# A change to a kernel

A Trainium2 kernel in Tile. Each change is traced through the code before it is run; then its result is given, and at the end why.

## The inputs

From the reference program:

~~~python
D_MODEL = 1024
BATCH = 1
SEQ = 1024
DEPTH = 1
CHUNK = 64
HEAD_DIM = 64
CONV_GROUPS = 8
CONV_DIM = CONV_GROUPS * HEAD_DIM
RWKV_HEADS = 8
RWKV_DIM = RWKV_HEADS * HEAD_DIM
MIX_DIM = CONV_DIM + RWKV_DIM
CONV_K = 3
DECAY_RANK = 64
ICLR_RANK = 64
GATE_RANK = 160
D_FF = 2816
RWKV_COLS = 3 * RWKV_DIM + DECAY_RANK + ICLR_RANK + GATE_RANK
IN_COLS = 3 * CONV_DIM + RWKV_COLS
RMS_EPS = 1e-6
GN_EPS = HEAD_DIM * 1e-5
PLE_DIM = 256
SWA_HEADS = 8
SWA_KV_HEADS = 2
SWA_GROUP = SWA_HEADS // SWA_KV_HEADS
WINDOW = 128
SWA_BLOCK = WINDOW
FOX_HEADS = 8
FOX_BLOCK = 128
D_FF_2 = 4 * D_MODEL
N_BRANCH = 2
SWA_Q = SWA_HEADS * HEAD_DIM
SWA_KV = SWA_KV_HEADS * HEAD_DIM
FOX_W = FOX_HEADS * HEAD_DIM
GATE_W = N_BRANCH * D_MODEL
SPLIT_POINTS = tuple(np.cumsum([SWA_Q, SWA_KV, SWA_KV, FOX_W, FOX_W, FOX_W, FOX_HEADS]).tolist())
D_IN = SPLIT_POINTS[-1] + GATE_W
_drawn_inputs = setup_inputs
def setup_inputs(seed=0):
    out = dict(first_inputs(seed))
    for name, value in second_inputs(seed + 1).items():
        if name != "x":
            out[name + "_2"] = value
    return out
def setup_inputs(seed=0):
    import zlib
    import numpy as np
    out = dict(_drawn_inputs(seed))
    spreads = {}
    factors = {'w2': 3.13,
     'a0': 3.302,
     'k_k': 5.714,
     'k_a': 5.447,
     'lnx_w': 5.952,
     'lnx_b': 8.0,
     'post_mix_g': 3.338,
     'pre_ffn_g': 3.315,
     'ffn_conv_b': 5.706,
     'post_ffn_g': 4.714,
     'g_mix_2': 8.0,
     'swa_sinks_2': 8.0,
     'g_mlp_2': 4.219,
     'g_ple_2': 8.0,
     'g_final_2': 2.878}
    for name, (base, spread) in spreads.items():
        noise = np.random.default_rng([zlib.crc32(name.encode()), seed]).standard_normal(out[name].shape)
        drawn = base * np.exp(spread * noise) if base else spread * noise
        out[name] = __import__('jax').numpy.asarray(drawn.astype(out[name].dtype))
    for name, factor in factors.items():
        out[name] = (out[name] * factor).astype(out[name].dtype)
    return out
~~~

## The kernel

This version passes the check below. Parts that the changes do not touch are left out, as marked.

~~~python
import math
from contextlib import ExitStack
import numpy as np
import concourse.bass as bass
import concourse.tile as tile
from concourse import mybir
from concourse.masks import make_identity
from concourse._compat import with_exitstack
F32 = mybir.dt.float32
F32R = mybir.dt.float32r
AF = mybir.ActivationFunctionType
ALU = mybir.AluOpType
AX = mybir.AxisListType
PSUM = bass.MemoryType.PSUM
D = 1024
NB = 8
H = 512
DC = math.exp(-0.5)
NEG = -1.0e30
CH1 = (5, 5, 4, 4, 4)
CH2 = (5, 5, 5, 5, 4, 4, 4)
BUFS = dict(am=2, q=10, t=32, nt=5, tp=14, tg=4, tr=1, mt=1, pr=1, nm=1, hst=1, xs=2, hw=2, wc=4, cd=2, sm=10, m4=4, edge=12)
PBUFS = dict(mm=3, sp=2, sc=2, sy=1)
class VecMap:
    def __init__(self, table):
        self.n, self.at = 0, {}
        for name, cols in table:
            self.at[name] = self.n
            self.n += cols
VM = VecMap((
    ("pre_mix_g", 8), ("conv_a_w", 12), ("shift_mu", 15), ("w0", 4), ("a0", 4), ("k_k", 4), ("k_a", 4),
    ("r_k", 4), ("lnx_w", 4), ("lnx_b", 4), ("post_mix_g", 8), ("pre_ffn_g", 8), ("ffn_conv_w", 132),
    ("ffn_conv_b", 44), ("post_ffn_g", 8), ("g_mix_2", 8), ("b_forget_2", 1), ("g_mlp_2", 8),
    ("g_ple_2", 8), ("g_final_2", 8),
))
class Tiles:
    def __init__(self, pool, bufs):
        self.pool, self.bufs = pool, bufs
    def __call__(self, tag, shape, dt=F32, name=None):
        return self.pool.tile(shape, dt, tag=tag, name=name or tag, bufs=self.bufs[tag])
class Kernel:
    def __init__(self, ctx, tc, vec):
        nc = self.nc = tc.nc
        e = ctx.enter_context
        c = self.const = e(tc.tile_pool(name="const", bufs=1))
        self.wp = e(tc.tile_pool(name="wp", bufs=2))
        self.tiny_pool = e(tc.tile_pool(name="tiny", bufs=2))
        self.a = Tiles(e(tc.tile_pool(name="act", bufs=1)), BUFS)
        self.p = Tiles(e(tc.tile_pool(name="psum", bufs=1, space=PSUM)), PBUFS)
        self.dp = e(tc.tile_pool(name="dram", bufs=1, space=bass.MemoryType.DRAM))
        self.vec = c.tile([128, VM.n], F32, name="vec")
        nc.sync.dma_start(out=self.vec, in_=vec)
        self.ident = c.tile([128, 128], F32, name="ident")
        make_identity(nc, self.ident)
        self.ones = c.tile([128, 128], F32R, name="ones_r")
        nc.vector.tensor_scalar(out=self.ones, in0=self.ident, scalar1=0.0, scalar2=1.0, op0=ALU.mult, op1=ALU.add)
    def t(self, name, dt=F32, tag="nt"):
        return self.a(tag, [128, H], dt, name)
    def q(self, name, dt=F32, shape=(128, 1024)):
        return self.a("q", list(shape), dt, name)
    def ps(self, tag, shape=(128, H), name=None):
        return self.p(tag, list(shape), F32, name or "ps_" + tag)
    def pair(self, tag="t", name="pr"):
        if tag == "q":
            x = self.q(name + "q", F32R, (128, 2, H))
            return x[:, 0], x[:, 1]
        return self.t(name + "h", F32R, tag), self.t(name + "l", F32R, tag)
    def dram(self, name, blocks):
        return self.dp.tile([blocks, 128, 1024], F32, name=name)
    def vc(self, name, i):
        c = VM.at[name] + i
        return self.vec[:, c:c + 1]
    def load(self, src, hf, name="ld", tag="nt"):
        x = self.t(name, tag=tag)
        self.nc.sync.dma_start(out=x, in_=src[:, hs(hf)])
        return x
    def split(self, src, pair):
        self.nc.scalar.copy(out=pair[0], in_=src)
        self.nc.vector.tensor_tensor(out=pair[1], in0=src, in1=pair[0], op=ALU.subtract)
    def load_w(self, wd, m, kb=8, cols=128):
        nc = self.nc
        raw = self.wp.tile([128, kb, cols], F32, tag="wr", name="wr")
        hi = self.wp.tile([128, kb, cols], F32R, tag="wh", name="wh")
        lo = self.wp.tile([128, kb, cols], F32R, tag="wl", name="wl")
        nc.sync.dma_start(out=raw, in_=wd[m])
        nc.scalar.copy(out=hi, in_=raw)
        nc.vector.tensor_tensor(out=lo, in0=raw, in1=hi, op=ALU.subtract)
        return hi, lo
    def mm3(self, w, x, hf, kb, cols=128, c0=0, n=H):
        ps = self.ps("mm")[:cols, :n]
        for j in range(kb):
            xh, xl = x[j][hf]
            for i, (a, b) in enumerate(((w[0], xh), (w[0], xl), (w[1], xh))):
                self.nc.tensor.matmul(
                    ps, lhsT=a[:, j, :cols], rhs=b[:, c0:c0 + n],
                    start=j == 0 and i == 0, stop=j == kb - 1 and i == 2)
        return ps
    def dense(self, wd, m, x, kb=8, halves=(0, 1), cols=128):
        w = self.load_w(wd, m, kb, cols)
        for hf in halves:
            yield hf, self.mm3(w, x, hf, kb, cols)
    def newton_rsqrt(self, v, q, th):
        nc = self.nc
        s, y, u = [self.tiny_pool.tile([128, 16], F32, tag=f"{th}{i}", name=f"tiny{i}")[:, :q] for i in range(1, 4)]
        nc.scalar.activation(out=s, in_=v, func=AF.Sqrt)
        nc.vector.reciprocal(y, s)
        nc.vector.tensor_tensor(out=u, in0=y, in1=y, op=ALU.mult)
        nc.vector.tensor_tensor(out=u, in0=u, in1=v, op=ALU.mult)
        nc.vector.tensor_scalar(out=u, in0=u, scalar1=-0.5, scalar2=1.5, op0=ALU.mult, op1=ALU.add)
        nc.vector.tensor_tensor(out=y, in0=y, in1=u, op=ALU.mult)
        return y
    def bcast_rsqrt(self, src, scale, add, op1=ALU.add, tag="nt"):
        nc = self.nc
        n = src.shape[-1]
        q = n // 32
        r = self.t("rs", tag=tag)[:, :n]
        nc.vector.transpose(out=r, in_=src)
        v = self.tiny_pool.tile([128, 16], F32, tag=tag + "0", name="tiny0")[:, :q]
        nc.vector.tensor_scalar(
            out=v, in0=r.rearrange("p (a b) -> p a b", b=32)[:, :, 0:1].rearrange("p a b -> p (a b)"),
            scalar1=scale, scalar2=add, op0=ALU.mult, op1=op1)
        y = self.newton_rsqrt(v, q, tag)
        nc.vector.transpose(
            out=r.rearrange("p (a b) -> p a b", b=32),
            in_=y.rearrange("p (a b) -> p a b", b=1).to_broadcast([128, q, 32]))
        return r
    def part_sum(self, x, lhs, tag="nt", ptag="sp"):
        n = x.shape[-1]
        pr = self.t("smh", F32R, tag)[:, :n], self.t("sml", F32R, tag)[:, :n]
        self.split(x, pr)
        ps = self.ps(ptag)[:, :n]
        self.nc.tensor.matmul(ps, lhsT=lhs, rhs=pr[0], start=True, stop=False)
        self.nc.tensor.matmul(ps, lhsT=lhs, rhs=pr[1], start=False, stop=True)
        return ps
    def rstd(self, srcs):
        nc = self.nc
        n = srcs[0].shape[-1]
        acc = None
        for s in srcs:
            sq = self.t("sq")[:, :n]
            nc.scalar.activation(out=sq, in_=s, func=AF.Square)
            if acc is not None:
                nc.vector.tensor_tensor(out=sq, in0=acc, in1=sq, op=ALU.add)
            acc = sq
        return self.bcast_rsqrt(self.part_sum(acc, self.ones), 1.0 / D, 1e-6)
    def norm_to(self, src, gname):
        nc = self.nc
        r = self.rstd(src)
        out = []
        for j in range(NB):
            x = self.t("xn")
            nc.vector.scalar_tensor_tensor(
                out=x, in0=src[j], scalar=self.vc(gname, j), in1=r, op0=ALU.mult, op1=ALU.mult)
            pr = self.pair(name="x")
            self.split(x, pr)
            out.append(pr)
        return out
    def norm_add(self, src, gname, res_d, hf):
        nc = self.nc
        r = self.rstd(src)
        for j in range(NB):
            x = self.load(res_d[j], hf, "res")
            nc.vector.scalar_tensor_tensor(
                out=src[j], in0=src[j], scalar=self.vc(gname, j), in1=r, op0=ALU.mult, op1=ALU.mult)
            nc.vector.tensor_tensor(out=src[j], in0=src[j], in1=x, op=ALU.add)
    def spill(self, src, dst, hf):
        for j in range(NB):
            self.nc.scalar.dma_start(out=dst[j][:, hs(hf)], in_=src[j])
    def load_pairs(self, srcs, hf, name="y", tag="t", tmp="nt"):
        out = []
        for s in srcs:
            x = self.load(s, hf, tag=tmp)
            pr = self.pair(tag, name)
            self.split(x, pr)
            out.append(pr)
        return out
def hs(hf):
    return slice(H * hf, H * hf + H)
def halves(x0, x1):
    return [list(p) for p in zip(x0, x1)]
def one(x, hf):
    return [{hf: p} for p in x]
class Mixer:
    def __init__(self, k, a, ya_d, yb_d):
        self.k, self.w, self.ya_d, self.yb_d = k, a, ya_d, yb_d
        nc = k.nc
        c = k.const
        self.d = {n: k.dram("d_" + n, 4) for n in ("sig", "aa", "g", "k", "r", "v")}
        self.d_l = k.dp.tile([8, 2, 16, 32, 32], F32, name="d_l")
        self.d_m = k.dp.tile([8, 2, 16, 8, 4, 32], F32, name="d_m")
        self.d_n = k.dp.tile([8, 4, 32, 32, 8], F32, name="d_n")
        self.hst = {}
        self.omu = c.tile([128, 15], F32, name="omu")
        self.oka = c.tile([128, 4], F32, name="oka")
        for t, n, name in ((self.omu, 15, "shift_mu"), (self.oka, 4, "k_a")):
            v = k.vec[:, VM.at[name]:VM.at[name] + n]
            nc.vector.tensor_scalar(out=t, in0=v, scalar1=-1.0, scalar2=1.0, op0=ALU.mult, op1=ALU.add)
        bo = k.t("bo")[:, 0:128]
        nc.vector.memset(bo, 0.0)
        nc.vector.memset(bo[0:64, 0:64], 1.0)
        nc.vector.memset(bo[64:128, 64:128], 1.0)
        self.bone = c.tile([128, 128], F32R, name="bone")
        nc.vector.tensor_copy(self.bone, bo)
        self.cmask = c.tile([128, H], F32, name="cmask")
        nc.vector.memset(self.cmask, 1.0)
        nc.vector.memset(self.cmask[:, 0:449:64], 0.0)
        self.amask = c.tile([128, 128], F32, name="amask")
        nc.gpsimd.memset(self.amask, 1.0)
        for p in (0, 64):
            for c0, base in ((0, -1), (64, 0)):
                blk = self.amask[p:p + 64, c0:c0 + 64]
                nc.gpsimd.affine_select(
                    out=blk, in_=blk, pattern=[[1, 64]], compare_op=ALU.is_ge, fill=0.0, base=base,
                    channel_multiplier=-1)
    def mix(self, blocks, mc, rows=128, tag="nt"):
        k = self.k
        nc = k.nc
        prev = None
        mu = k.vc("shift_mu", mc)[:rows]
        for hf, ps in blocks:
            o = k.t("mix", tag=tag)
            nc.scalar.activation(out=o[:rows], in_=ps, func=AF.Copy, scale=self.omu[:rows, mc:mc + 1])
            nc.vector.scalar_tensor_tensor(
                out=o[:rows, 1:], in0=ps[:, :-1], scalar=mu, in1=o[:rows, 1:], op0=ALU.mult, op1=ALU.add)
            if prev is not None:
                nc.vector.scalar_tensor_tensor(
                    out=o[:rows, 0:1], in0=prev, scalar=mu, in1=o[:rows, 0:1], op0=ALU.mult, op1=ALU.add)
            else:
                prev = k.a("m4", [128, 1], name="edge")[:rows]
                nc.scalar.copy(out=prev, in_=ps[:, H - 1:H])
            yield hf, o
    def low_rank(self, j, hf, name, terms, func, bias=None):
        k = self.k
        nc = k.nc
        ps = k.ps("mm", name="psl")
        for i, (w, x) in enumerate(terms):
            nc.tensor.matmul(ps, lhsT=w[:, 128 * j:128 * j + 128], rhs=x, start=i == 0, stop=i == len(terms) - 1)
        o = k.t("lo")
        if bias is not None:
            nc.scalar.activation(out=o, in_=ps, func=func, bias=k.vc(bias, j))
        else:
            nc.scalar.copy(out=o, in_=ps)
        nc.scalar.dma_start(out=self.d[name][j][:, hs(hf)], in_=o)
    def decay_rate(self, xn):
        k = self.k
        nc = k.nc
        w = k.t("wa_w", tag="tp")
        nc.sync.dma_start(out=w, in_=self.w["w2a2"])
        for hf, x in self.mix(k.dense(self.w["w_in1"], 24, xn), 12):
            nc.scalar.activation(out=x[0:64], in_=x[0:64], func=AF.Tanh)
            for j in range(4):
                self.low_rank(j, hf, "sig", [(w[0:64], x[0:64])], AF.Sigmoid, "w0")
                self.low_rank(j, hf, "aa", [(w[64:128], x[64:128])], AF.Sigmoid, "a0")
    def gate(self, xn):
        k = self.k
        nc = k.nc
        w = [k.t(n, tag="tg") for n in ("g2a_w", "g2b_w")]
        nc.sync.dma_start(out=w[0], in_=self.w["g2a"])
        nc.sync.dma_start(out=w[1][:32], in_=self.w["g2b"])
        g0 = {}
        for hf, x in self.mix(k.dense(self.w["w_in1"], 25, xn), 13, tag="tg"):
            nc.scalar.activation(out=x, in_=x, func=AF.Sigmoid)
            g0[hf] = x
        for hf, x in self.mix(k.dense(self.w["w_in1t"], 0, xn, cols=32), 14, rows=32):
            nc.scalar.activation(out=x[:32], in_=x[:32], func=AF.Sigmoid)
            for j in range(4):
                self.low_rank(j, hf, "g", [(w[0], g0[hf]), (w[1][:32], x[:32])], None)
    def krv(self, j, xn):
        for n, b in (("k", 1), ("r", 0), ("v", 2)):
            for hf, t in self.mix(self.k.dense(self.w["w_in1"], 12 + 4 * b + j, xn), 4 * b + j):
                self.k.nc.scalar.dma_start(out=self.d[n][j][:, hs(hf)], in_=t)
    def conv(self, j, xn):
# ... lines 273 to 276 left out
        for hf, ps in k.dense(w, j, xn):
            nc.scalar.copy(out=z[hf], in_=ps)
        for hf, ps in k.dense(w, 8 + j, xn):
            nc.vector.tensor_tensor(out=z[hf], in0=z[hf], in1=ps, op=ALU.mult)
            nc.scalar.activation(out=o[hf], in_=z[hf], func=AF.Copy, scale=cw(2))
            for i in (1, 2):
                nc.vector.scalar_tensor_tensor(
# ... lines 284 to 288 left out
        for hf, ps in k.dense(w, 4 + j, xn):
            nc.vector.tensor_tensor(out=o[hf], in0=o[hf], in1=ps, op=ALU.mult)
            nc.scalar.dma_start(out=self.ya_d[j][:, hs(hf)], in_=o[hf])
    def pre(self, u):
        k = self.k
        nc = k.nc
        j, hf = u
        d = self.d
        ch = lambda ap: ap.rearrange("p (c t) -> p c t", t=64)
        sig = k.load(d["sig"][j], hf, "sig", "tp")
        kt = k.load(d["k"][j], hf, "kt", "tp")
        aa = k.load(d["aa"][j], hf, "aa", "tp")
        rt = k.load(d["r"][j], hf, "rt", "tp")
        vt = k.load(d["v"][j], hf, "vt", "tp")
        cum = k.t("cum", tag="tp")
        nc.vector.tensor_tensor_scan(
            out=cum, data0=self.cmask, data1=sig, initial=0.0, op0=ALU.mult, op1=ALU.add)
        W, Wi = k.t("W", tag="tp"), k.t("Wi", tag="tp")
        nc.scalar.activation(out=W, in_=cum, func=AF.Exp, scale=-DC)
        nc.scalar.activation(out=Wi, in_=cum, func=AF.Exp, scale=DC)
        wc = k.a("wc", [128, 8])
        nc.scalar.copy(out=wc, in_=W[:, 63:512:64])
        sq = k.t("sq", tag="tp")
        nc.scalar.activation(out=sq, in_=kt, func=AF.Square, scale=k.vc("k_k", j))
        rn = k.bcast_rsqrt(k.part_sum(sq, self.bone, tag="tp"), 1.0, 1e-24, op1=ALU.max, tag="tp")
        kk = k.t("kk", tag="tp")
        nc.vector.scalar_tensor_tensor(out=kk, in0=kt, scalar=k.vc("k_k", j), in1=rn, op0=ALU.mult, op1=ALU.mult)
        ar = k.q("ar", shape=(128, 8, 2, 64))
        bk = k.q("bk", shape=(128, 8, 2, 64))
        nc.vector.scalar_tensor_tensor(
            out=ar[:, :, 0, 1:], in0=ch(kk)[:, :, 1:], scalar=-1.0, in1=ch(W)[:, :, :-1], op0=ALU.mult, op1=ALU.mult)
        nc.vector.tensor_scalar(
            out=ar[:, :, 0, 0:1], in0=ch(kk)[:, :, 0:1], scalar1=-1.0, scalar2=None, op0=ALU.mult)
        nc.vector.tensor_tensor(out=ar[:, :, 1, :], in0=ch(rt), in1=ch(W), op=ALU.mult)
        nc.vector.tensor_tensor(out=kk, in0=kk, in1=aa, op=ALU.mult)
        nc.vector.tensor_tensor(out=bk[:, :, 0, :], in0=ch(kk), in1=ch(Wi), op=ALU.mult)
        nc.scalar.activation(out=aa, in_=aa, func=AF.Identity, scale=k.vc("k_a", j), bias=self.oka[:, j:j + 1])
        nc.vector.tensor_tensor(out=aa, in0=aa, in1=kt, op=ALU.mult)
        nc.vector.tensor_tensor(out=bk[:, :, 1, :], in0=ch(aa), in1=ch(Wi), op=ALU.mult)
        nc.vector.scalar_tensor_tensor(
            out=aa, in0=rt, scalar=k.vc("r_k", j), in1=aa, op0=ALU.mult, op1=ALU.mult)
        bv = k.t("bv", tag="tp")
        nc.vector.tensor_tensor(out=bv, in0=k.part_sum(aa, self.bone, tag="tp"), in1=vt, op=ALU.mult)
        return u, ar, bk, vt, wc, bv
    def solve(self, st):
        k = self.k
        nc = k.nc
        (j, hf), ar, bk, vt, wc, bv = st
        ui = 2 * j + hf
        am = k.a("am", [128, 8, 2, 128], name="am")
        for g in range(2):
            for p in range(2):
                q = slice(64 * p, 64 * p + 64)
                ps = k.ps("sp", (128, 4, 128), "psA")
                for i in range(4):
                    nc.tensor.matmul(
                        ps[:, i, :], lhsT=bk[q, 4 * g + i].rearrange("p a t -> p (a t)"),
                        rhs=ar[q, 4 * g + i].rearrange("p a t -> p (a t)"), start=True, stop=True)
                nc.vector.tensor_tensor(
                    out=am[:, 4 * g:4 * g + 4, p], in0=ps,
                    in1=self.amask.rearrange("p (a t) -> p a t", a=1).to_broadcast([128, 4, 128]), op=ALU.mult)
        amu = am.rearrange("p c h t -> p (c h) t")
        d_l, d_m, d_n = self.d_l[ui], self.d_m[ui], self.d_n[ui]
        for b in range(2):
            nc.sync.dma_start(out=d_l[b].rearrange("u i t -> i u t"), in_=amu[32 * b:32 * b + 32, :, 32 * b:32 * b + 32])
        lt = k.q("lt", shape=(128, 32, 32))
        for r in range(4):
            nc.sync.dma_start(out=lt[32 * r:32 * r + 32], in_=d_l.rearrange("b u i t -> (b u) i t"))
        bt = k.q("bt", shape=(128, 8, 128))
        uv = k.q("uv", shape=(128, 8, 128))
        nc.gpsimd.memset(uv[0:64], 0.0)
        for g in range(2):
            ps = k.ps("sp", (128, 4, 128), "psB")
            for i in range(4):
                nc.tensor.transpose(ps[:, i], bk[:, 4 * g + i].rearrange("p a t -> p (a t)"), k.ident)
            nc.scalar.copy(out=bt[:, 4 * g:4 * g + 4], in_=ps)
        ps = k.ps("sp", (128, 4, 128), "psV")
        for i in range(4):
            nc.tensor.transpose(ps[:, i], vt[:, 128 * i:128 * i + 128], k.ident)
        for p in range(2):
            nc.scalar.copy(out=uv[64:128, p:7 + p:2], in_=ps[64 * p:64 * p + 64])
        nc.vector.memset(lt.rearrange("p a b -> p (a b)")[:, 0:31 * 33 + 1:33], 1.0)
        mt = k.a("mt", [128, 8, 32])
        nc.gpsimd.memset(mt, 0.0)
        for r in range(4):
            nc.gpsimd.memset(mt[32 * r:32 * r + 32].rearrange("p a b -> p (a b)")[:, r:r + 7 * 36 + 1:36], 1.0)
        pr = k.a("pr", [128, 8, 32])
        for t in range(1, 32):
            m = t // 4 + 1
            nc.vector.tensor_tensor(
                out=pr[:, 0:m, 0:t + 1], in0=mt[:, 0:m, 0:t + 1],
                in1=lt[:, 0:t + 1, t:t + 1].rearrange("p i o -> p o i").to_broadcast([128, m, t + 1]), op=ALU.mult)
            nc.vector.tensor_reduce(out=mt[:, 0:m, t:t + 1], in_=pr[:, 0:m, 0:t + 1], axis=AX.X, op=ALU.add)
        for r in range(4):
            nc.sync.dma_start(out=d_m[:, :, :, r].rearrange("b u s t -> (b u) s t"), in_=mt[32 * r:32 * r + 32])
        nm = k.a("nm", [128, 32, 8])
        nc.vector.tensor_copy(nm, mt.rearrange("p s t -> p t s"))
        nc.sync.dma_start(out=d_n.rearrange("r u t s -> (r u) t s"), in_=nm)
        for b in range(2):
            nc.sync.dma_start(
                out=amu[32 * b:32 * b + 32, :, 32 * b:32 * b + 32], in_=d_m[b].rearrange("u s r t -> (s r) u t"))
        return ar, am, bt, uv, wc, bv, d_n
    def chain(self, u, st):
        k = self.k
        nc = k.nc
        j, hf = u
        ar, am, bt, uv, wcs, bv, d_n = st
        amu = am.rearrange("p c h t -> p (c h) t")
        tr = k.a("tr", [64, 16, 4, 8])
        for r in range(4):
            nc.sync.dma_start(out=tr[0:32, :, r], in_=d_n[r, 0:16].rearrange("u t s -> t u s"))
        ps = k.ps("sc", (128, 16, 32), "psR")
        for x in range(16):
            nc.tensor.matmul(
                ps[32:64, x], lhsT=amu[0:32, x, 32:64], rhs=tr[0:32, x].rearrange("p r s -> p s r"),
                start=True, stop=True)
        nc.scalar.copy(out=tr[32:64].rearrange("p u r s -> p u (r s)"), in_=ps[32:64])
        ps = k.ps("sc", (128, 16, 32), "psT")
        for x in range(16):
            nc.tensor.matmul(
                ps[0:32, x], lhsT=tr[32:64, x].rearrange("p r s -> p (r s)"), rhs=amu[32:64, x, 32:64],
                start=True, stop=True)
        nc.scalar.copy(out=amu[0:32, :, 32:64], in_=ps[0:32])
        hst = k.a("hst", [128, 9, 64])
        if hf:
            nc.sync.dma_start(out=hst[:, 0], in_=self.hst[j])
        psy = k.ps("sy", (128, 8, 64), "psy")
        for c in range(8):
            first = hf == 0 and c == 0
            ps = k.ps("sc", (128, 64), "psX")
            xs = k.a("xs", [64, 128])
            for p in range(2):
                q = slice(64 * p, 64 * p + 64)
                nc.tensor.matmul(ps[q], lhsT=am[:, c, p, 0:64], rhs=uv[:, c, q], start=True, stop=first)
                if not first:
                    nc.tensor.matmul(ps[q], lhsT=ar[q, c, 0], rhs=hst[q, c], start=False, stop=True)
            for p in range(2):
                q = slice(64 * p, 64 * p + 64)
                nc.vector.tensor_copy(xs[:, q], ps[q])
            ps = k.ps("sc", (128, 128), "psU")
            for p in range(2):
                q = slice(64 * p, 64 * p + 64)
                nc.tensor.matmul(ps[0:64, q], lhsT=am[0:64, c, p, 0:64], rhs=xs[:, q], start=True, stop=True)
            nc.scalar.copy(out=uv[0:64, c], in_=ps[0:64])
            ps = k.ps("sc", (128, 64), "psH")
            for p in range(2):
                q = slice(64 * p, 64 * p + 64)
                nc.tensor.matmul(ps[q], lhsT=bt[:, c, q], rhs=uv[:, c, q], start=True, stop=True)
            wc = wcs[:, c:c + 1]
            if first:
                nc.vector.tensor_scalar(out=hst[:, 1], in0=ps, scalar1=wc, scalar2=None, op0=ALU.mult)
            else:
                hw = k.a("hw", [128, 64])
                nc.scalar.activation(out=hw, in_=hst[:, c], func=AF.Copy, scale=wc)
                nc.vector.scalar_tensor_tensor(
                    out=hst[:, c + 1], in0=ps, scalar=wc, in1=hw, op0=ALU.mult, op1=ALU.add)
            for p in range(2):
                q = slice(64 * p, 64 * p + 64)
                nc.tensor.matmul(psy[q, c], lhsT=uv[:, c, q], rhs=am[:, c, p, 64:128], start=True, stop=first)
                if not first:
                    nc.tensor.matmul(psy[q, c], lhsT=hst[q, c], rhs=ar[q, c, 1], start=False, stop=True)
        if not hf:
            self.hst[j] = k.dp.tile([128, 64], F32, name="d_h")
            nc.sync.dma_start(out=self.hst[j], in_=hst[:, 8])
        return psy, bv
    def post(self, u, psy, bv):
        k = self.k
        nc = k.nc
        j, hf = u
        y = k.t("y", tag="tg")
        nc.scalar.copy(out=y, in_=psy.rearrange("p c t -> p (c t)"))
        total = k.part_sum(y, self.bone, tag="tg", ptag="sy")
        nc.vector.scalar_tensor_tensor(out=y, in0=total, scalar=-1.0 / 64, in1=y, op0=ALU.mult, op1=ALU.add)
        sq = k.t("ysq", tag="tg")
        nc.scalar.activation(out=sq, in_=y, func=AF.Square)
        rs = k.bcast_rsqrt(k.part_sum(sq, self.bone, tag="tg", ptag="sy"), 1.0 / 64, 64e-5, tag="tg")
        nc.vector.scalar_tensor_tensor(out=y, in0=y, scalar=k.vc("lnx_w", j), in1=rs, op0=ALU.mult, op1=ALU.mult)
        nc.vector.scalar_tensor_tensor(out=y, in0=y, scalar=k.vc("lnx_b", j), in1=bv, op0=ALU.add, op1=ALU.add)
        gg = k.load(self.d["g"][j], hf, "gg", tag="tg")
        nc.vector.tensor_tensor(out=y, in0=y, in1=gg, op=ALU.mult)
        nc.scalar.dma_start(out=self.yb_d[j][:, hs(hf)], in_=y)
class GatedUp:
    def __init__(self, k, w, nff):
        self.k, self.w, self.nff = k, w, nff
        self.edge = {}
    def __call__(self, j, x, hvs):
        k, nff = self.k, self.nff
        nc = k.nc
        out, ts = {}, {}
        for part in (0, 1):
            m = part * nff + j
            c = lambda i: k.vc("ffn_conv_w", i * 2 * nff + m)
            for hf, ps in k.dense(self.w, m, x, halves=hvs):
                t = k.t("ft", tag="tg")
                nc.scalar.activation(out=t, in_=ps, func=AF.Identity, bias=k.vc("ffn_conv_b", m), scale=c(2))
                nc.vector.scalar_tensor_tensor(
                    out=t[:, 1:], in0=ps[:, :-1], scalar=c(1), in1=t[:, 1:], op0=ALU.mult, op1=ALU.add)
                nc.vector.scalar_tensor_tensor(
                    out=t[:, 2:], in0=ps[:, :-2], scalar=c(0), in1=t[:, 2:], op0=ALU.mult, op1=ALU.add)
                if hf == 0:
                    self.edge[m] = k.a("edge", [128, 2])
                    nc.scalar.copy(out=self.edge[m], in_=ps[:, H - 2:])
                else:
                    e = self.edge.pop(m)
                    nc.vector.scalar_tensor_tensor(
                        out=t[:, 0:1], in0=e[:, 1:2], scalar=c(1), in1=t[:, 0:1], op0=ALU.mult, op1=ALU.add)
                    nc.vector.scalar_tensor_tensor(
                        out=t[:, 0:2], in0=e, scalar=c(0), in1=t[:, 0:2], op0=ALU.mult, op1=ALU.add)
                if part == 0:
                    nc.scalar.activation(out=t, in_=t, func=AF.Gelu_apprx_tanh)
                    ts[hf] = t
                else:
                    nc.vector.tensor_tensor(out=t, in0=ts[hf], in1=t, op=ALU.mult)
                    out[hf] = k.pair(("q", "tp")[hf], "h")
                    k.split(t, out[hf])
        return out
class SquaredUp:
    def __init__(self, k, w):
        self.k, self.w = k, w
    def __call__(self, j, x, hvs):
        k = self.k
        out = {}
        for hf, ps in k.dense(self.w, j, x, halves=hvs):
            t = k.t("ft", tag="tg")
            k.nc.scalar.activation(out=t, in_=ps, func=AF.Relu)
            k.nc.vector.tensor_tensor(out=t, in0=t, in1=t, op=ALU.mult)
            out[hf] = k.pair(("q", "tp")[hf], "h")
            k.split(t, out[hf])
        return out
class Ffn:
    def __init__(self, k, up, w_dn, chunks, seed=None):
        self.k, self.up, self.w_dn, self.chunks = k, up, w_dn, chunks
        self.acc = None
        self.seed = seed
        self.first = {}
    def begin(self, x, hf, js):
        for j in js:
            self.first.setdefault(j, {}).update(self.up(j, x, (hf,)))
    def alloc(self):
        k = self.k
        acc = []
        for m in range(NB):
            if m < 4:
                if m % 2 == 0:
                    am = k.a("am", [128, 2, 1024], name="acc")
                t = am[:, m % 2]
            else:
                t = k.q("acc")
            acc.append(t)
            if self.seed is not None:
                k.nc.sync.dma_start(out=t, in_=self.seed[m])
        self.acc = acc
    def down(self, ci, hid, hvs, fresh):
        k = self.k
        for m in range(NB):
            for hf, ps in k.dense(self.w_dn[ci], m, hid, kb=len(hid), halves=hvs):
                o = self.acc[m][:, hs(hf)]
                if fresh:
                    k.nc.scalar.copy(out=o, in_=ps)
                else:
                    k.nc.vector.tensor_tensor(out=o, in0=o, in1=ps, op=ALU.add)
    def run(self, x, finish):
        n = self.chunks
        j0 = 0
        for ci in range(len(n)):
            js = range(j0, j0 + n[ci])
            j0 += n[ci]
            if ci < len(n) - 1:
                hid = [self.first[j] for j in js] if ci == 0 else [self.up(j, x, (0, 1)) for j in js]
                if ci == 0:
                    self.alloc()
                self.down(ci, hid, (0, 1), ci == 0 and self.seed is None)
            else:
                for hf in range(2):
                    hid = [self.up(j, x, (hf,)) for j in js]
                    self.down(ci, hid, (hf,), False)
                    finish(hf, [t[:, hs(hf)] for t in self.acc])
class Attention:
    def __init__(self, k, a, xn, sw_d, fx_d, gt_d, mask):
        self.k, self.w, self.xn = k, a, xn
        self.sw_d, self.fx_d, self.gt_d = sw_d, fx_d, gt_d
        self.d_c = k.dp.tile([8, 1024], F32, name="d_c")
        nc = k.nc
        self.sinks = k.const.tile([128, 8], F32, name="sinks")
        nc.sync.dma_start(out=self.sinks, in_=a["sinks"][0:1, :].to_broadcast([128, 8]))
        self.cmsk = mask
        nc.gpsimd.memset(self.cmsk, 0.0)
        nc.gpsimd.affine_select(
            out=self.cmsk, in_=self.cmsk, pattern=[[-1, 128]], compare_op=ALU.is_ge, fill=NEG, base=0,
            channel_multiplier=1)
    def gate(self, m, hvs):
        k = self.k
        for hf, ps in k.dense(self.w["w_in2g"], m, self.xn, halves=hvs):
            g = k.t("gt", tag="tp")
            k.nc.scalar.activation(out=g, in_=ps, func=AF.Tanh, scale=0.5)
            k.nc.scalar.dma_start(out=self.gt_d[m][:, hs(hf)], in_=g)
    def forget(self):
        k = self.k
        nc = k.nc
        z, e, l = [k.q(n)[:8] for n in ("fz", "fe", "fl")]
        for hf, ps in k.dense(self.w["w_in2f"], 0, self.xn, cols=8):
            nc.scalar.activation(out=z[:, hs(hf)], in_=ps, func=AF.Identity, bias=k.vc("b_forget_2", 0)[:8])
        nc.scalar.activation(out=e, in_=z, func=AF.Abs)
        nc.scalar.activation(out=e, in_=e, func=AF.Exp, scale=-1.0)
        nc.vector.tensor_scalar(out=z, in0=z, scalar1=-1.0, scalar2=0.0, op0=ALU.mult, op1=ALU.max)
        nc.scalar.activation(out=l, in_=e, func=AF.Ln, bias=1.0)
        nc.vector.tensor_tensor(out=z, in0=z, in1=l, op=ALU.add)
        nc.vector.tensor_scalar(out=l, in0=e, scalar1=1.0, scalar2=None, op0=ALU.add)
# ... lines 597 to 602 left out
    def values(self, m):
# ... lines 604 to 607 left out
        for hf, ps in k.dense(self.w["w_in2"], m, self.xn):
            v = k.t("v")
            nc.scalar.copy(out=v, in_=ps)
            pt = k.ps("sp", (128, 4, 128), "psv")
            for i in range(4):
                nc.tensor.transpose(pt[:, i], v[:, 128 * i:128 * i + 128], k.ident)
            k.split(pt, (h[:, 4 * hf:4 * hf + 4], l[:, 4 * hf:4 * hf + 4]))
        return h, l
    def queries(self, m):
        k = self.k
        nc = k.nc
        s = k.a("am", [128, 2, 1024], F32R, "qs")
        for hf, ps in k.dense(self.w["w_in2"], m, self.xn):
            for e in range(2):
                own, other = slice(64 * e, 64 * e + 64), slice(64 - 64 * e, 128 - 64 * e)
                nc.scalar.activation(out=s[own, e, hs(hf)], in_=ps[own], func=AF.Copy, scale=0.125)
                nc.vector.scalar_tensor_tensor(
                    out=s[other, e, hs(hf)], in0=ps[own], scalar=0.125, in1=s[own, e, hs(hf)],
                    op0=ALU.mult, op1=ALU.subtract)
        return s
# ... lines 628 to 632 left out
        for hf, ps in k.dense(self.w["w_in2"], m, self.xn):
# ... lines 634 to 641 left out
    def small(self, n=1):
        return self.k.a("sm", [128, n], name="sm")
# ... lines 644 to 658 left out
    def swa_block(self, kv, i, qs, kh, kl, v, bias):
# ... lines 660 to 663 left out
        m, nm, sm, es = [self.small(4) for _ in range(4)]
        sc = k.q("S", shape=(128, 4, 256))
        for b in range(2):
            ps = k.ps("sc", (128, 2, 256), "pss")
# ... lines 668 to 687 left out
        return sc, lo, n
    def swa_pv(self, kv, i, v, sc, lo, n):
        k = self.k
        nc = k.nc
        po = k.ps("sy", (128, 2, 256), "pso")[0:64]
        nkb = n // 128
        for b in range(nkb):
            pt = k.ps("sp", (128, 4, 128), "pst")
# ... lines 696 to 707 left out
        nc.scalar.copy(out=y, in_=po)
# ... lines 709 to 712 left out
    def fox_bias(self, j):
        cs = []
        for e in range(2):
            c = self.k.q("cb")
            self.k.nc.sync.dma_start(out=c, in_=self.d_c[2 * j + e:2 * j + e + 1, :].to_broadcast([128, 1024]))
            cs.append(c)
        return cs
    def fox_scores(self, st, g):
# ... lines 721 to 737 left out
                    ps = k.ps("sc", name="pss")[:, :n]
# ... lines 739 to 763 left out
        return out
    def fox_pv(self, j, v, g, sc):
        k = self.k
        nc = k.nc
        po = k.ps("sy", (128, 2, 256), "pso")[0:64]
# ... lines 769 to 773 left out
                pt = k.ps("sp", (128, 4, 128), "pst")
# ... lines 775 to 788 left out
        nc.scalar.copy(out=y, in_=po)
# ... lines 790 to 793 left out
        def filler(n=1):
            for _ in range(n):
                if gates:
                    self.gate(*gates.pop(0))
# ... lines 798 to 834 left out
    def __init__(self, k, a, sw_d, fx_d, gt_d, res_d, h_d):
        self.k, self.w, self.gt_d, self.res_d, self.h_d = k, a, gt_d, res_d, h_d
        self.y_d = [sw_d[j] for j in range(4)] + [fx_d[j] for j in range(4)]
    def load(self, hf):
        return one(self.k.load_pairs(self.y_d, hf), hf)
# ... lines 840 to 857 left out
        src = []
# ... lines 859 to 865 left out
def ple_proj(k, a, pj_d):
    p = halves(*[k.load_pairs([a["p"][0], a["p"][1]], hf, "p", "q", "tg") for hf in range(2)])
    for m in range(NB):
        for hf, ps in k.dense(a["w_pp"], m, p, kb=2):
            o = k.t("pj", tag="tg")
            k.nc.scalar.copy(out=o, in_=ps)
            k.nc.scalar.dma_start(out=pj_d[m][:, hs(hf)], in_=o)
def ple(k, a, xn, hf, acc, pj_d, out, pieces):
    nc = k.nc
    for c0, n in pieces:
# ... lines 876 to 885 left out
        src = [acc[m][:, ts] for m in range(NB)]
# ... lines 887 to 893 left out
def tile_blocks(ctx, tc, a, out):
# ... lines 895 to 907 left out
    def w_out(hf):
        y = one(k.load_pairs([ya_d[j] for j in range(4)] + [yb_d[j] for j in range(4)], hf), hf)
        src = []
        for m in range(NB):
            for _, ps in k.dense(a["w_out"], m, y, halves=(hf,)):
                t = k.t("mx", tag=("t", "tp")[hf])
                nc.scalar.copy(out=t, in_=ps)
                src.append(t)
        return src
    def w_out_norm(src, hf):
        k.norm_add(src, "post_mix_g", a["x"], hf)
        k.spill(src, h_d, hf)
        for j, p in enumerate(k.norm_to(src, "pre_ffn_g")):
            ff_in[j][hf] = p
    hold = {}
    def w_out0():
        hold["src"] = w_out(0)
# ... lines 925 to 941 left out
        psy, bv = mixer.chain(units[i], st)
# ... lines 943 to 956 left out
    def finish1(hf, src):
        k.norm_add(src, "post_ffn_g", h_d, hf)
        k.spill(src, h2_d, hf)
        for j, p in enumerate(k.norm_to(src, "g_mix_2")):
            at_in[j][hf] = p
# ... lines 962 to 968 left out
        src = br.run(y, hf)
# ... lines 970 to 976 left out
    def finish2(hf, src):
        for j, p in enumerate(k.norm_to(src, "g_ple_2")):
            pl_in[j][hf] = p
    ff2.run(ff_in, finish2)
    ple(k, a, pl_in, 0, ff2.acc, pj_d, out, ((0, 512),))
    ple(k, a, pl_in, 1, ff2.acc, pj_d, out, ((0, 256), (256, 256)))
def _blocks(w, cols=128):
    kk, m = w.shape
    return np.ascontiguousarray(w.reshape(kk // 128, 128, m // cols, cols).transpose(2, 1, 0, 3))
def _feature_major(x):
    return np.ascontiguousarray(x.T).reshape(-1, 128, x.shape[0])
def _chunks(w, sizes):
    out, j = [], 0
    for n in sizes:
        out.append(_blocks(w[128 * j:128 * (j + n)]))
        j += n
    return out
def _vectors(inputs):
    v = np.zeros((128, VM.n), np.float32)
    for name, c in VM.at.items():
        x = np.asarray(inputs[name]).reshape(-1)
        n = -(-x.size // 128)
        b = np.zeros(n * 128, x.dtype)
        b[:x.size] = x
        v[:, c:c + n] = b.reshape(n, 128).T
    return v
# ... lines 1003 to 1028 left out
def kernel(**inputs):
# ... lines 1030 to 1033 left out
    def dram(name, x):
        if isinstance(x, list):
            return [dram(f"{name}_{n}", y) for n, y in enumerate(x)]
        arrays[f"in_{name}"] = x
        return nc.dram_tensor(f"in_{name}", x.shape, mybir.dt.from_np(x.dtype), kind="ExternalInput").ap()
    a = {n: dram(n, x) for n, x in lay_out(inputs).items()}
    out = nc.dram_tensor("out_0", (8, 128, 1024), F32, kind="ExternalOutput").ap()
# ... lines 1041 to 1045 left out
~~~

## The check

Each version is built for the chip and then run in the instruction-level simulator with its race detector on. The run must end, and the outputs must be finite and agree with the reference within bounds. A version can fail by a data race, a semaphore race, a deadlock, NaN or inf, wrong values, a read of memory that it has not written, or a refusal by the build. The simulator fills memory that was never written with NaN and refuses most reads of bytes that still belong to an earlier tile. Tile gives a tile its slot at its first write; tiles of one tag take their slots in the order in which the code first writes them, while other ready work may be reordered; a deadlock over slots is found when the kernel is built.

## Change 1, to the kernel above

~~~diff
--- before.py
+++ after.py
@@ -19,7 +19,7 @@
 NEG = -1.0e30
 CH1 = (5, 5, 4, 4, 4)
 CH2 = (5, 5, 5, 5, 4, 4, 4)
-BUFS = dict(am=2, q=10, t=32, nt=5, tp=14, tg=4, tr=1, mt=1, pr=1, nm=1, hst=1, xs=2, hw=2, wc=4, cd=2, sm=10, m4=4, edge=12)
+BUFS = dict(am=2, q=10, t=32, nt=5, tp=14, tg=4, tr=1, mt=1, pr=1, nm=1, hst=1, xs=2, wc=4, cd=2, sm=10, m4=4, edge=12)
 PBUFS = dict(mm=3, sp=2, sc=2, sy=1)
 class VecMap:
     def __init__(self, table):
@@ -52,8 +52,16 @@
         nc.sync.dma_start(out=self.vec, in_=vec)
         self.ident = c.tile([128, 128], F32, name="ident")
         make_identity(nc, self.ident)
-        self.ones = c.tile([128, 128], F32R, name="ones_r")
-        nc.vector.tensor_scalar(out=self.ones, in0=self.ident, scalar1=0.0, scalar2=1.0, op0=ALU.mult, op1=ALU.add)
+        self.ones = c.tile([128, 1], F32, name="ones")
+        nc.vector.memset(self.ones, 1.0)
+        self.heads = c.tile([128, 2], F32, name="heads")
+        self.bone = c.tile([128, 128], F32, name="bone")
+        nc.vector.memset(self.bone, 0.0)
+        nc.vector.memset(self.heads, 0.0)
+        for p in range(2):
+            q = slice(64 * p, 64 * p + 64)
+            nc.vector.memset(self.bone[q, q], 1.0)
+            nc.vector.memset(self.heads[q, p:p + 1], 1.0)
     def t(self, name, dt=F32, tag="nt"):
         return self.a(tag, [128, H], dt, name)
     def q(self, name, dt=F32, shape=(128, 1024)):
@@ -109,28 +117,32 @@
         nc.vector.tensor_scalar(out=u, in0=u, scalar1=-0.5, scalar2=1.5, op0=ALU.mult, op1=ALU.add)
         nc.vector.tensor_tensor(out=y, in0=y, in1=u, op=ALU.mult)
         return y
-    def bcast_rsqrt(self, src, scale, add, op1=ALU.add, tag="nt"):
+    def rsqrt_sum(self, x, cols, scale, add, op1=ALU.add, th="nt", ptag="sp"):
         nc = self.nc
-        n = src.shape[-1]
-        q = n // 32
-        r = self.t("rs", tag=tag)[:, :n]
-        nc.vector.transpose(out=r, in_=src)
-        v = self.tiny_pool.tile([128, 16], F32, tag=tag + "0", name="tiny0")[:, :q]
-        nc.vector.tensor_scalar(
-            out=v, in0=r.rearrange("p (a b) -> p a b", b=32)[:, :, 0:1].rearrange("p a b -> p (a b)"),
-            scalar1=scale, scalar2=add, op0=ALU.mult, op1=op1)
-        y = self.newton_rsqrt(v, q, tag)
-        nc.vector.transpose(
-            out=r.rearrange("p (a b) -> p a b", b=32),
-            in_=y.rearrange("p (a b) -> p a b", b=1).to_broadcast([128, q, 32]))
+        n = x.shape[-1]
+        nh, nb = cols.shape[-1], n // 128
+        q = nh * nb
+        ps = self.ps(ptag)[:, :q]
+        for i in range(nb):
+            nc.tensor.matmul(
+                ps[:, nh * i:nh * i + nh], lhsT=x[:, 128 * i:128 * i + 128], rhs=cols, start=True, stop=True)
+        v = self.tiny_pool.tile([128, 16], F32, tag=th + "0", name="tiny0")[:, :q]
+        nc.vector.tensor_scalar(out=v, in0=ps, scalar1=scale, scalar2=add, op0=ALU.mult, op1=op1)
+        y = self.newton_rsqrt(v, q, th)
+        if nh > 1:
+            yb = self.t("yb", tag=th)[:, :n]
+            nc.scalar.copy(
+                out=yb.rearrange("p (a b) -> p a b", a=q),
+                in_=y.rearrange("p (a b) -> p a b", b=1).to_broadcast([128, q, n // q]))
+        r = self.ps(ptag)[:, :n]
+        for i in range(nb):
+            blk = slice(128 * i, 128 * i + 128)
+            yi = yb[:, blk] if nh > 1 else y[:, i:i + 1].to_broadcast([128, 128])
+            nc.tensor.transpose(r[:, blk], yi, self.ident)
         return r
-    def part_sum(self, x, lhs, tag="nt", ptag="sp"):
-        n = x.shape[-1]
-        pr = self.t("smh", F32R, tag)[:, :n], self.t("sml", F32R, tag)[:, :n]
-        self.split(x, pr)
-        ps = self.ps(ptag)[:, :n]
-        self.nc.tensor.matmul(ps, lhsT=lhs, rhs=pr[0], start=True, stop=False)
-        self.nc.tensor.matmul(ps, lhsT=lhs, rhs=pr[1], start=False, stop=True)
+    def head_sum(self, x, ptag="sp"):
+        ps = self.ps(ptag)
+        self.nc.tensor.matmul(ps, lhsT=self.bone, rhs=x, start=True, stop=True)
         return ps
     def rstd(self, srcs):
         nc = self.nc
@@ -142,7 +154,7 @@
             if acc is not None:
                 nc.vector.tensor_tensor(out=sq, in0=acc, in1=sq, op=ALU.add)
             acc = sq
-        return self.bcast_rsqrt(self.part_sum(acc, self.ones), 1.0 / D, 1e-6)
+        return self.rsqrt_sum(acc, self.ones, 1.0 / D, 1e-6)
     def norm_to(self, src, gname):
         nc = self.nc
         r = self.rstd(src)
@@ -195,12 +207,6 @@
         for t, n, name in ((self.omu, 15, "shift_mu"), (self.oka, 4, "k_a")):
             v = k.vec[:, VM.at[name]:VM.at[name] + n]
             nc.vector.tensor_scalar(out=t, in0=v, scalar1=-1.0, scalar2=1.0, op0=ALU.mult, op1=ALU.add)
-        bo = k.t("bo")[:, 0:128]
-        nc.vector.memset(bo, 0.0)
-        nc.vector.memset(bo[0:64, 0:64], 1.0)
-        nc.vector.memset(bo[64:128, 64:128], 1.0)
-        self.bone = c.tile([128, 128], F32R, name="bone")
-        nc.vector.tensor_copy(self.bone, bo)
         self.cmask = c.tile([128, H], F32, name="cmask")
         nc.vector.memset(self.cmask, 1.0)
         nc.vector.memset(self.cmask[:, 0:449:64], 0.0)
@@ -310,7 +316,7 @@
         nc.scalar.copy(out=wc, in_=W[:, 63:512:64])
         sq = k.t("sq", tag="tp")
         nc.scalar.activation(out=sq, in_=kt, func=AF.Square, scale=k.vc("k_k", j))
-        rn = k.bcast_rsqrt(k.part_sum(sq, self.bone, tag="tp"), 1.0, 1e-24, op1=ALU.max, tag="tp")
+        rn = k.rsqrt_sum(sq, k.heads, 1.0, 1e-24, op1=ALU.max, th="tp")
         kk = k.t("kk", tag="tp")
         nc.vector.scalar_tensor_tensor(out=kk, in0=kt, scalar=k.vc("k_k", j), in1=rn, op0=ALU.mult, op1=ALU.mult)
         ar = k.q("ar", shape=(128, 8, 2, 64))
@@ -328,7 +334,7 @@
         nc.vector.scalar_tensor_tensor(
             out=aa, in0=rt, scalar=k.vc("r_k", j), in1=aa, op0=ALU.mult, op1=ALU.mult)
         bv = k.t("bv", tag="tp")
-        nc.vector.tensor_tensor(out=bv, in0=k.part_sum(aa, self.bone, tag="tp"), in1=vt, op=ALU.mult)
+        nc.vector.tensor_tensor(out=bv, in0=k.head_sum(aa), in1=vt, op=ALU.mult)
         return u, ar, bk, vt, wc, bv
     def solve(self, st):
         k = self.k
@@ -415,33 +421,27 @@
         psy = k.ps("sy", (128, 8, 64), "psy")
         for c in range(8):
             first = hf == 0 and c == 0
-            ps = k.ps("sc", (128, 64), "psX")
+            ps = k.ps("sc", (128, 128), "psX")[0:64]
             xs = k.a("xs", [64, 128])
             for p in range(2):
                 q = slice(64 * p, 64 * p + 64)
-                nc.tensor.matmul(ps[q], lhsT=am[:, c, p, 0:64], rhs=uv[:, c, q], start=True, stop=first)
+                nc.tensor.matmul(ps[:, q], lhsT=am[:, c, p, 0:64], rhs=uv[:, c, q], start=True, stop=first)
                 if not first:
-                    nc.tensor.matmul(ps[q], lhsT=ar[q, c, 0], rhs=hst[q, c], start=False, stop=True)
+                    nc.tensor.matmul(ps[:, q], lhsT=ar[q, c, 0], rhs=hst[q, c], start=False, stop=True)
+            nc.vector.tensor_copy(xs, ps)
+            ps = k.ps("sc", (128, 128), "psU")[0:64]
             for p in range(2):
                 q = slice(64 * p, 64 * p + 64)
-                nc.vector.tensor_copy(xs[:, q], ps[q])
-            ps = k.ps("sc", (128, 128), "psU")
+                nc.tensor.matmul(ps[:, q], lhsT=am[0:64, c, p, 0:64], rhs=xs[:, q], start=True, stop=True)
+            nc.scalar.copy(out=uv[0:64, c], in_=ps)
+            ps = k.ps("sc", (128, 64), "psH")
+            if not first:
+                nc.tensor.matmul(ps, lhsT=k.ident, rhs=hst[:, c], start=True, stop=False, skip_group_check=True)
             for p in range(2):
                 q = slice(64 * p, 64 * p + 64)
-                nc.tensor.matmul(ps[0:64, q], lhsT=am[0:64, c, p, 0:64], rhs=xs[:, q], start=True, stop=True)
-            nc.scalar.copy(out=uv[0:64, c], in_=ps[0:64])
-            ps = k.ps("sc", (128, 64), "psH")
-            for p in range(2):
-                q = slice(64 * p, 64 * p + 64)
-                nc.tensor.matmul(ps[q], lhsT=bt[:, c, q], rhs=uv[:, c, q], start=True, stop=True)
-            wc = wcs[:, c:c + 1]
-            if first:
-                nc.vector.tensor_scalar(out=hst[:, 1], in0=ps, scalar1=wc, scalar2=None, op0=ALU.mult)
-            else:
-                hw = k.a("hw", [128, 64])
-                nc.scalar.activation(out=hw, in_=hst[:, c], func=AF.Copy, scale=wc)
-                nc.vector.scalar_tensor_tensor(
-                    out=hst[:, c + 1], in0=ps, scalar=wc, in1=hw, op0=ALU.mult, op1=ALU.add)
+                nc.tensor.matmul(
+                    ps[q], lhsT=bt[:, c, q], rhs=uv[:, c, q], start=first, stop=True, skip_group_check=True)
+            nc.scalar.activation(out=hst[:, c + 1], in_=ps, func=AF.Copy, scale=wcs[:, c:c + 1])
             for p in range(2):
                 q = slice(64 * p, 64 * p + 64)
                 nc.tensor.matmul(psy[q, c], lhsT=uv[:, c, q], rhs=am[:, c, p, 64:128], start=True, stop=first)
@@ -457,11 +457,11 @@
         j, hf = u
         y = k.t("y", tag="tg")
         nc.scalar.copy(out=y, in_=psy.rearrange("p c t -> p (c t)"))
-        total = k.part_sum(y, self.bone, tag="tg", ptag="sy")
+        total = k.head_sum(y, "sy")
         nc.vector.scalar_tensor_tensor(out=y, in0=total, scalar=-1.0 / 64, in1=y, op0=ALU.mult, op1=ALU.add)
         sq = k.t("ysq", tag="tg")
         nc.scalar.activation(out=sq, in_=y, func=AF.Square)
-        rs = k.bcast_rsqrt(k.part_sum(sq, self.bone, tag="tg", ptag="sy"), 1.0 / 64, 64e-5, tag="tg")
+        rs = k.rsqrt_sum(sq, k.heads, 1.0 / 64, 64e-5, th="tg", ptag="sy")
         nc.vector.scalar_tensor_tensor(out=y, in0=y, scalar=k.vc("lnx_w", j), in1=rs, op0=ALU.mult, op1=ALU.mult)
         nc.vector.scalar_tensor_tensor(out=y, in0=y, scalar=k.vc("lnx_b", j), in1=bv, op0=ALU.add, op1=ALU.add)
         gg = k.load(self.d["g"][j], hf, "gg", tag="tg")
~~~

### Trace

1. The hunks in order.
- `BUFS`: tag `hw` is removed.
- `Kernel.__init__`: `ones` becomes F32 [128,1]. New const tiles are `heads` [128,2] and `bone` F32 [128,128], filled by VectorE memsets.
- `bcast_rsqrt` becomes `rsqrt_sum`: column sums by matmul into a `ptag` PSUM tile, a Newton step, an optional SBUF tile `yb` (tag `th`), and PE transposes into a second `ptag` tile, which is returned.
- `part_sum` becomes `head_sum`: one fp32 matmul with `bone`.
- `rstd` calls `rsqrt_sum`, so `r` lives in PSUM tag `sp`.
- `Mixer.__init__`: `bo` and `self.bone` are removed.
- `pre`: `rn` and the `bv` sum use the new helpers (tags `tp`, `sp`).
- `chain`: psX becomes (128,128)[0:64] with heads along columns. psH is seeded by an identity matmul, and `hw` is removed.
- `post`: the new helpers on tags `sy` and `tg`.

2. Constants. `heads[0:64,0]=1` and `heads[64:128,1]=1` over a zeroed tile. `bone` is block-diagonal ones. All bytes are written before use, and starts 0 and 64 are quadrant starts. The printed uses of `hw`, `self.bone` on Mixer, `part_sum` and `bcast_rsqrt` are all gone. The rest of `ple` and `tile_blocks` is left out.

3. `rsqrt_sum` with `ones`, n=512: nh=1, nb=4, q=4. Matmul i gives `ps[t, i]` = sum over features of token 128i+t. Each has `start=True, stop=True`, so clearing the bits leaves earlier columns' data intact. `yi = y[:, i:i+1].to_broadcast([128,128])`, so yi[t,c]=y[t,i], and the transpose gives r[c, 128i+t]=y[t,i], which is correct on all partitions. For n=256 (`ple` pieces): nb=2, q=2, same layout. The step-0 operand to a PE transpose is new; the Trainium skill does not say whether it is allowed, so this stays an open build risk.

4. `rsqrt_sum` with `heads`: nh=2, q=8, n//q=64. `ps[t, 2i+h]` is head h's sum. `yb` viewed as (8,64) gives column 128i+64h+c = y[t,2i+h]. Block i transposed gives r[64h+c, 128i+t], so each head's 64 partitions get their own value. The consumers have one PSUM input each (`in1=rn`, `in1=rs`, `in1=r`), with in0 in SBUF.

5. Slots. `sp` has 2 slots. `ps` is released after the `tensor_scalar`, and `r` after its 8 readers in `norm_to` or `norm_add`; neither loop allocates `sp`. In `post`, `sy` has 1 slot: psy is freed by the copy, `total` by the mean subtraction, `ps` by `v`, then `r` is written. Each release precedes the next first write. On `tg` (4 slots), y, ysq, yb and gg are needed, and ysq is free after the matmuls. PSUM remains 3+2+2+1=8 banks, since (128,128) fp32 is 512 B, padded to a bank.

6. psH arithmetic. Old: hst[c+1]=ps·wc+hst[c]·wc. New, not first: `ident` times `hst[:, c]` with `start=True` writes all 128 partitions × 64 columns, clearing and setting bits on four quadrants. Then `ps[0:64]` and `ps[64:128]` with `start=False` add. The Copy with `scale=wcs[:, c:c+1]` gives (hst+btᵀuv)·wc, which is equal. At hf=0, c=0 both matmuls use `start=True` on different quadrants. At hf=1, c=0, `hst[:, 0]` comes from the DMA. All three matmuls contract over 128 partitions from 0, so they share one row tile.

7. psX bits. The order for c≥1 is: A0 `start=True` to partitions 0:64, columns 0:64; B0 accumulates there; A1 `start=True` to columns 64:128; B1 accumulates. Does A1's clear harm group 0? The Trainium skill, "TensorE: Matmul & The Clock Gate", states that matmuls start and end in program order, so group 0 has finished adding. Clearing touches bits, not data. The sums are right if the writes do not collide.

8. psX row tiles. A0 and A1 contract over 128 partitions. B0 reads `ar[0:64, c, 0]` and `hst[0:64, c]`, tile row 0. B1 reads `ar[64:128, c, 0]` and `hst[64:128, c]`, tile row 64. In the old code B0 wrote partitions 0:64 and B1 partitions 64:128: one bank, but quadrants {0,1} against {2,3}. In the new code both write `ps[:, q]` of `[0:64]`: one bank, quadrants 0 and 1, disjoint columns. The Trainium skill, "PSUM — Partial Sum Buffer", states that different row tiles may not access one bank at once, and that software must synchronise them. It also reports that two TensorE writes from different row tiles into one bank × quadrant raised the collision error, with different addresses giving no protection.

9. Is anything ordering B0 and B1? Both are TensorE instructions on the same tile, and they have queue order only. B1 needs `hst[64:128, c]`, written by the same ScalarE activation that B0 already waited for, so no fresh wait falls between them. A1 needs `am` and `uv[:, c]`, ready before A0. The only instruction between them is A1, a full-row matmul. A1 overlaps both in rows, which may serialise the hardware in practice, but it is no semaphore.

10. Does the unchanged `psy` code contradict this? There B0 writes `psy[0:64, c]` from rows 0:64 and B1 writes `psy[64:128, c]` from rows 64:128. These share a bank but differ in quadrant, like the old psX. In `solve`, each p gets its own psA tile. So no printed line of the passing code has two disjoint row tiles writing one bank × quadrant of one PSUM tile; the new psX is the first. The passing code does put a full-row and a half-row matmul into one region back to back (A1 then B1), which shows that pairing is tolerated, and it leaves some doubt whether A1 counts as a separator.

11. psU: both matmuls use rows 0:64 (`am[0:64,...]`, `xs[:, q]`) and write columns 0:64 and 64:128 with `start=True, stop=True`, as before. `tensor_copy(xs, ps)` now reads 64×128 from partition 0, with every byte written, including at `first`, where A0 and A1 alone cover both halves.

12. Precision. Plain fp32 matmuls replace the hi/lo pairs, the same form as the fp32 matmuls in `chain`. Sums and transposes land in fp32 PSUM, so the values stay within rounding.

13. Weighing. Values, written bytes, bits and slot counts close in steps 2 to 7 and 11. The build risks (the broadcast transpose operand, one-column fp32 matmuls) are unproven either way. The one fault the printed lines show is steps 8 to 9: `nc.tensor.matmul(ps[:, q], lhsT=ar[q, c, 0], rhs=hst[q, c], ...)` for p=0 and p=1 writes one bank × quadrant from row tiles 0 and 64 with no semaphore between. It is first met at the first unit's c=1. The forecast is a PSUM bank conflict, with a pass as the next most likely result if the full-row A1 is treated as ordering the pair.

Verdict before the run: it fails with a data race (chance of passing: 36 in 100).

### Result

The version failed with a data race.

~~~text
PsumBankConflict: PSUM bank conflict (core 0): PE WRITE(psX_1426) and the earlier PE WRITE(psX_1426) both use PSUM bank 6, partitions 0-31, and nothing orders them: the earlier instruction is PE instruction #672 and engine PE is only synchronized with PE instructions through #666. PSUM collision: two Tensor Engine matmuls from different row tiles (stationary operands at SBUF partitions 0 and 64, tiling mode 64x64) write the same PSUM bank quadrant (partitions 0-63 and 0-63) without ordering. The PE array runs different row tiles of one tiling mode concurrently; on trn2 this is NRT error 1004 (PSUM_COLLISION) at 4 or more fp32 columns per matmul and silently wrong sums at 1-2 columns.
Prior Instruction I-1429 :  PE Matmult wait:S[Activation_49]>=148 out=[dt.float32@psX_1426_set:[[128, 64], [1, 64]]] in=[dt.float32@hst_1409_set+64:[[576, 64], [1, 64]], dt.float32@ar_959_set+128:[[1024, 64], [1, 64]]] start_tensor_calc=False stop_tensor_calc=True tile_size=(64, 64) tile_position=(0, 0) 
Current Instruction I-1431 :  PE Matmult out=[dt.float32@psX_1426_set+64:[[128, 64], [1, 64]]] in=[dt.float32@hst_1409_set+36928:[[576, 64], [1, 64]], dt.float32@ar_959_set+65664:[[1024, 64], [1, 64]]] start_tensor_calc=False stop_tensor_calc=True tile_size=(64, 64) tile_position=(64, 0)  update:S[PE_49]+=8
~~~

## Trying a fix

Step 8 found this fault: the message's stationary operands at partitions 0 and 64 are its B0 and B1, here I-1429 and I-1431 on `psX_1426`, bank 6. Step 9's missing order is synchronization only through #666. The repair must separate the two heads' PSUM quadrants.

~~~diff
--- before.py
+++ after.py
@@ -422,12 +422,14 @@
         for c in range(8):
             first = hf == 0 and c == 0
-            ps = k.ps("sc", (128, 128), "psX")[0:64]
+            ps = k.ps("sc", (128, 64), "psX")
             xs = k.a("xs", [64, 128])
             for p in range(2):
                 q = slice(64 * p, 64 * p + 64)
-                nc.tensor.matmul(ps[:, q], lhsT=am[:, c, p, 0:64], rhs=uv[:, c, q], start=True, stop=first)
+                nc.tensor.matmul(ps[q], lhsT=am[:, c, p, 0:64], rhs=uv[:, c, q], start=True, stop=first)
                 if not first:
-                    nc.tensor.matmul(ps[:, q], lhsT=ar[q, c, 0], rhs=hst[q, c], start=False, stop=True)
-            nc.vector.tensor_copy(xs, ps)
+                    nc.tensor.matmul(ps[q], lhsT=ar[q, c, 0], rhs=hst[q, c], start=False, stop=True)
+            for p in range(2):
+                q = slice(64 * p, 64 * p + 64)
+                nc.vector.tensor_copy(xs[:, q], ps[q])
             ps = k.ps("sc", (128, 128), "psU")[0:64]
             for p in range(2):
~~~

Head 0 now writes partitions 0:64 and head 1 writes 64:128, so row tiles 0 and 64 share no bank quadrant. Two copies fill both halves of `xs`, as in the passing kernel, and the slot count is unchanged. The new sums and the identity-seeded psH stay. The remaining risk is a fault that the early stop hid: later units, `post`, or a left-out reader of the PSUM-resident `r` in `ple`. A pass is the likelier result. Chance of passing: 85 in 100.

The patched version passed the check.

The run confirms that separate quadrants end the conflict, and that no later fault stops the check; the patched version was not run on a chip. The patch cures the fault and gives up `psX`'s column layout with its single copy; the rest of the change stays. The cause's "must separate the two heads' PSUM quadrants" is too strong: a PSUM tile per head, or a real wait, would also do.

## Why change 1 failed

The deciding rule is in the message and on the page that step 8 cites: TensorE writes from different row tiles of one tiling mode into one bank × quadrant must be synchronised by software, disjoint columns or not. Before the change, `ps[q]` protected these lines by sending each row tile to its own quadrants, as the unchanged `psy[q, c]` still does. On a chip, overlap of the pair gives error 1004 at this width; whether the matmul between them prevents overlap is not run.

The trace in hindsight. The forecast was right. Steps 8 and 9 decided it, and both hold. The result settles step 10's doubt for the checker: A1 is no separator. It also settles the build risks of steps 3 and 13: the build accepted the broadcast transpose operand and the one-column matmuls, and the patched version keeps them; on a chip, not run. The trace named no second fault. Step 2's claim on removed names and step 5's slot counts for `sp`, `sy` and `tg` cover printed lines only; `ple` and `tile_blocks` are partly left out, and the patched version's pass closes them for the check.

To carry over. When a change moves matmul outputs from separate partition ranges to separate columns of one PSUM tile, list each matmul's operand start partition and row count; two different row tiles of one tiling mode landing on one bank × quadrant need a real wait or an explicit drain between them, separate quadrants or separate banks. Queue order is not such a wait, and the check does not take a full-row matmul between them for one.
